# A change to a kernel

A Trainium2 kernel in Tile. Each change is traced through the code before it is run; then its result is given, and at the end why.

## The inputs

From the reference program:

~~~python
D_MODEL = 1024
BATCH = 1
SEQ = 128
DEPTH = 2
DEC_BATCH = 1
DEC_SEQ = 512
PAST_LEN = 128
GRID_W = 64
HEAD_DIM = 64
NA_HEADS = 4
NA_WIN_R = 8
NA_WIN_C = 16
MLA_HEADS = 4
MLA_NOPE = 64
MLA_ROPE = 32
MLA_V = 64
MLA_Q_RANK = 192
MLA_KV_RANK = 128
SWA_HEADS = 4
SWA_KV_HEADS = 2
SWA_WINDOW = 128
SWA_BLOCK = 128
POOL_WINDOWS = (2, 4, 8, 16)
POOL_GROUP = 64
N_POOL = len(POOL_WINDOWS)
POOL_WIDTH = N_POOL * POOL_GROUP
BRANCH_W = 256
N_BRANCH = 4
D_FF = 2752
CONV_W = 3
Q_BLOCK = 128
ROPE_BASE = 10000.0
EPS = 1e-6
NEG_INF = -1e30
ATT_SCALE = HEAD_DIM ** -0.5
MLA_SCALE = (MLA_NOPE + MLA_ROPE) ** -0.5
IN_A = 3 * NA_HEADS * HEAD_DIM
IN_B = MLA_Q_RANK + MLA_KV_RANK + MLA_ROPE
IN_C = (SWA_HEADS + 2 * SWA_KV_HEADS) * HEAD_DIM
IN_D = POOL_WIDTH
IN_DIM = IN_A + IN_B + IN_C + IN_D
kernel_name = 'hybrid_diffusion_prefix_trunk_step'
~~~

The reference program's inputs, by name, type and shape:

~~~text
x_prompt: float32 [1, 128, 1024]
x_sample: float32 [1, 512, 1024]
cache_na_k: float32 [1, 2, 128, 4, 64]
cache_na_v: float32 [1, 2, 128, 4, 64]
cache_mla_ckv: float32 [1, 2, 128, 128]
cache_mla_krope: float32 [1, 2, 128, 32]
cache_swa_k: float32 [1, 2, 128, 2, 64]
cache_swa_v: float32 [1, 2, 128, 2, 64]
c: float32 [1, 1024]
c_ctx: float32 [1024]
w_mod: float32 [2, 1024, 6144]
b_mod: float32 [2, 6144]
g_attn_pre: float32 [2, 1024]
g_attn_post: float32 [2, 1024]
g_ffn_pre: float32 [2, 1024]
g_ffn_post: float32 [2, 1024]
w_in: float32 [2, 1024, 1888]
w_gate: float32 [2, 1024, 4096]
b_gate: float32 [2, 4096]
na_rpb: float32 [2, 4, 15, 31]
mla_q_norm: float32 [2, 192]
mla_w_uq: float32 [2, 192, 384]
mla_kv_norm: float32 [2, 128]
mla_w_ukv: float32 [2, 128, 512]
swa_sink: float32 [2, 4]
pool_w: float32 [2, 4, 64, 64]
pool_scale: float32 [2, 256]
w_branch: float32 [2, 4, 256, 1024]
w_out: float32 [2, 1024, 1024]
ffn_w_up: float32 [2, 1024, 5504]
ffn_conv: float32 [2, 3, 5504]
ffn_w_down: float32 [2, 2752, 1024]
~~~

## The kernel

This version passes the check below. Parts that the changes do not touch are left out, as marked.

~~~python
import numpy as np
import concourse.bacc as bacc
import concourse.bass as bass
import concourse.tile as tile
from concourse import mybir
from concourse.bass_utils import run_bass_kernel_spmd
F32 = mybir.dt.float32
F32R = mybir.dt.float32r
AF = mybir.ActivationFunctionType
ALU = mybir.AluOpType
PSUM = bass.MemoryType.PSUM
DRAM = bass.MemoryType.DRAM
AX = mybir.AxisListType.X
D = 1024
# ... lines 15 to 17 left out
TOK = 640
# ... lines 19 to 21 left out
MLA_SCALE = 96.0 ** -0.5
# ... lines 23 to 33 left out
C_ID, C_J, C_COSC, C_SINC, C_COSB, C_SINB, C_WIN, C_TP, C_TN, C_COR, C_INV = np.cumsum(
    [0, 128, 128, 256, 256, 128, 128, 64, 128, 128, 32]).tolist()
C_N = C_INV + 2
def constants():
# ... lines 38 to 42 left out
    def rope(half, pos):
        inv = f(10000.0) ** (-np.arange(half, dtype=f) / f(half))
        ang = pos.astype(f)[:, None] * inv.astype(f)[None, :]
        return np.cos(ang).astype(f), np.sin(ang).astype(f)
    t = np.arange(512)
    for half, c0, s0 in ((16, C_COSC, C_SINC), (8, C_COSB, C_SINB)):
        cr, sr = rope(half, t // 64)
        cc, sc = rope(half, t % 64)
        cos = np.concatenate([cr, cr, cc, cc], 1)
        sin = np.concatenate([-sr, sr, -sc, sc], 1)
        w = 4 * half
        for tab, o in ((cos, c0), (sin, s0)):
# ... lines 55 to 58 left out
    out[:, C_WIN:C_WIN + 64] = np.where((w >= start) & (w < start + 16), 0.0, NEG)
    i, j = p[:, None], p[None, :]
    out[:, C_TP:C_TP + 128] = np.where(j >= i, 0.0, NEG)
    out[:, C_TN:C_TN + 128] = np.where(j <= i, 0.0, NEG)
    for tile_i in range(2):
        for g in range(2):
            win = (2, 4, 8, 16)[tile_i * 2 + g]
            rows = slice(64 * g, 64 * g + 64)
# ... lines 67 to 76 left out
class Kernel:
    def __init__(self, nc, tc, i, o, cst, depth=DEPTH):
        self.nc, self.tc, self.i, self.o, self.depth = nc, tc, i, o, depth
        self.cst_dram = cst
        self.uid = 0
    def pool(self, name, bufs=1, space=None, side=None):
# ... lines 83 to 87 left out
        return self.tc.tile_pool(name=name, bufs=bufs, reuse_waits="tile", **kw)
    def t(self, pool, shape, tag, dt=F32, bufs=None):
        self.uid += 1
        kw = {} if bufs is None else {'bufs': bufs}
        return pool.tile(list(shape), dt, tag=tag, name=f"{tag}_{self.uid}", **kw)
    def ps(self, tag):
        return self.t(self.psp, [128, 512], tag, bufs=PSB[tag])
    def unit(self, src, a, b):
        nc = self.nc
        n = a * b
# ... lines 98 to 104 stand in the diff
    def split(self, hi, lo, src, scale=None):
        nc = self.nc
        if scale is None:
            nc.scalar.copy(hi, src)
            nc.vector.tensor_tensor(out=lo, in0=src, in1=hi.bitcast(F32), op=ALU.subtract)
        else:
            nc.scalar.mul(hi, src, scale)
            nc.vector.scalar_tensor_tensor(out=lo, in0=src, scalar=scale, in1=hi.bitcast(F32),
                                           op0=ALU.mult, op1=ALU.subtract)
    def row(self, n):
        return self.t(self.st, [128, 128], "row", bufs=1)[:n]
    def transpose(self, out, in_, ident):
        self.nc.tensor.transpose(out, in_, ident)
    def run(self):
        nc, tc = self.nc, self.tc
        from contextlib import ExitStack
        with ExitStack() as es:
            es.enter_context(nc.allow_low_precision("operands split exactly into two float32r parts"))
            self.psp = es.enter_context(self.pool("psum", space=PSUM))
            self.cp = es.enter_context(self.pool("const"))
            self.st = es.enter_context(self.pool("stat"))
# ... lines 126 to 129 left out
            self.cst = self.t(self.cp, [128, C_N], "cst")
            nc.scalar.dma_start(out=self.cst, in_=self.cst_dram)
            self.ident = self.cst[:, C_ID:C_ID + 128]
            self.J = self.cst[:, C_J:C_J + 128]
# ... lines 134 to 136 left out
            self.xin.append(self.i['x_prompt'][0])
            self.hT = self.t(self.hp, [128, 2, KT, TOK], "hT", F32R)
            self.acc = self.t(self.hp, [128, KT * TOK], "acc")
# ... lines 140 to 144 left out
            with self.pool("start", bufs=8) as sp:
# ... lines 146 to 149 left out
                for t in range(NT):
                    if t:
                        nc.sync.dma_start(out=x[:, t, :], in_=self.xin[t])
                    junk = self.t(self.hp, [128, 2, 1280], "yx", bufs=2)[:, 0, :D]
# ... lines 154 to 159 left out
    def cond(self):
# ... lines 161 to 165 left out
        nc.scalar.activation(th, rows, AF.Tanh, scale=0.5)
        nc.vector.scalar_tensor_tensor(out=th, in0=th, scalar=1.0, in1=rows, op0=ALU.add, op1=ALU.mult)
        ps = self.ps("tr")
        self.transpose(ps[:, :16], th, self.ident[:16, :16])
        self.sc = self.t(self.cp, [128, KT, 2], "silu_c")
        nc.vector.tensor_scalar(self.sc, ps[:, :16].rearrange("p (s k) -> p k s", s=2), 0.5, None,
                                op0=ALU.mult)
    def params(self, l):
        nc, i = self.nc, self.i
        L = {'l': l}
# ... lines 176 to 185 left out
        ps = self.ps("tr")
# ... lines 187 to 196 left out
        sink = self.t(self.cp, [128, 4], f"sink{l}")
# ... lines 198 to 219 left out
            ps = self.ps("tr")
# ... lines 221 to 223 left out
    def mod_units(self, l, start=None):
        nc, i = self.nc, self.i
        L = self.lay[l]
        for b in range(3):
            ps = self.ps("py")
            for k in range(KT):
                w = self.t(self.wp if start is None or b else start, [128, 2048], "w")
                nc.sync.dma_start(out=w, in_=i['w_mod'][l, 128 * k:128 * k + 128, b * 2048:b * 2048 + 2048])
                for g in range(4):
                    nc.tensor.matmul(ps[32 * g:32 * g + 2, :], lhsT=self.sc[:, k, :],
                                     rhs=w[:, 512 * g:512 * g + 512], start=k == 0, stop=k == KT - 1,
                                     tile_position=(0, 32 * g))
# ... lines 236 to 238 left out
    def mod_rows(self, l, b, ps, start):
        nc = self.nc
        L = self.lay[l]
# ... lines 242 to 254 left out
        tr = self.ps("tr")
        for k in range(4):
            self.transpose(tr[:, 128 * k:128 * k + 128], rows[:, 128 * k:128 * k + 128], self.ident)
        tv = tr.rearrange("p (b g r) -> p g b r", b=4, g=4)
# ... lines 259 to 268 left out
    def mod_gate(self, l, half):
        nc, i = self.nc, self.i
        L = self.lay[l]
# ... lines 272 to 275 left out
        bias = i['b_mod'][l, (3 * half + 2) * D:(3 * half + 3) * D].rearrange("(k p) -> k p", p=128)
# ... lines 277 to 292 left out
        nc.scalar.activation(junk, xt, AF.Square, accum_out=ss)
        r = self.rstd(ss, D)
        nc.vector.tensor_scalar(y, xt, r, None, op0=ALU.mult)
    def modulate(self, t, y, f, L, half):
# ... lines 297 to 300 left out
        for q in range(2):
            ps = self.ps("tr")
            pv = ps.rearrange("p (k n) -> p k n", k=4)
# ... lines 304 to 327 left out
    def nat(self, ps, t, units, n, c0=0):
# ... lines 329 to 333 left out
        for hi, lo in units:
            for a in range(hi.shape[1]):
# ... lines 336 to 338 left out
                nc.tensor.matmul(ps, lhsT=hT[:, 1, kk, c], rhs=hi[:, a, c0:c0 + n], start=False, stop=last)
# ... lines 340 to 348 left out
    def sweep(self, weights_outer, parts, offs):
        nc = self.nc
        n = len(parts)
        def step(ps, q, o):
            lh, ll, hi, lo = parts[q]
            c = slice(o, o + 128)
# ... lines 355 to 357 left out
        if weights_outer:
            pss = [self.ps("mm" if t < 3 else "sc") for t in range(NT)]
# ... lines 360 to 365 left out
                ps = self.ps("mm")
# ... lines 367 to 369 left out
    def win(self, l, c0, n, a):
        src = self.i['w_in'][l, :, c0:c0 + n].rearrange("(k p) n -> p k n", p=128)
        return [self.unit(src[:, a * u:a * u + a, :], a, n) for u in range(KT // a)]
    def attention_phase(self, l, mod, units):
        nc, i, tc = self.nc, self.i, self.tc
        L = self.lay[l]
# ... lines 376 to 378 left out
        with self.pool("att_r", side="right") as ap:
            self.ap, self.lp = ap, lp
            C = self.proj_c(l, units)
            yD = self.mixer_d(l)
            A = self.proj_a(l)
# ... lines 384 to 388 left out
            with tc.issue_after(self.anchor):
                self.taps(l)
                if l + 1 < self.depth:
                    self.lay.append(self.params(l + 1))
            left.__exit__(None, None, None)
            self.gates(l, 0, yA, mod, (0, 0, 0, 0, 0, 1, 2, 2))
            left = self.pool("out_l", side="left")
            lp = left.__enter__()
            self.mT = self.t(lp, [128, 2, KT, TOK], "mT", F32R)
            self.gates(l, 1, yB, mod, (2, 2, 2, 2, 1, 1, 1, 0), last=True)
            if l == 0:
                for half in range(2):
                    self.mod_gate(l, half)
        with self.pool("out_r", side="right") as rp:
# ... lines 403 to 418 stand in the diff
            cos = cos.unsqueeze(1).to_broadcast([128, 2, 2, w])
        else:
            o3, t3, x3 = [v.rearrange("p (h d) -> p h d", d=w) for v in (out, tmp, x)]
            cos = cos.to_broadcast([128, heads, w])
        nc.vector.tensor_tensor(out=o3, in0=x3, in1=cos, op=ALU.mult)
        sin = self.cst[:, sin0 + t * w:sin0 + t * w + w].rearrange("p (a b d) -> p a b d", a=2, b=2)
        t4 = tmp.rearrange("p (h a b d) -> p h a b d", a=2, b=2, d=half)
        x4 = x.rearrange("p (h a b d) -> p h a b d", a=2, b=2, d=half)
        for b in range(2):
            nc.vector.tensor_tensor(out=t4[:, :, :, b, :], in0=x4[:, :, :, 1 - b, :],
                                    in1=sin[:, :, b, :].unsqueeze(1).to_broadcast([128, heads, 2, half]), op=ALU.mult)
        nc.vector.tensor_tensor(out=o3, in0=o3, in1=t3, op=ALU.add)
    def units_c(self, l):
        return self.win(l, NC0, 256, 4), self.win(l, NC0 + 256, 256, 4)
    def proj_c(self, l, units):
        nc, i, lp = self.nc, self.i, self.lp
        q_u, kv_u = units
        B = self.t(lp, [128, 3328], "cb")
        qT = B[:, 0:1280].rearrange("p (a n) -> p a n", a=2)
        kT = B[:, 1280:2176]
        v = B[:, 2176:2944].rearrange("p (k n) -> p k n", k=6)
        ck = self.stage()
        nc.scalar.dma_start(out=ck[:, :128], in_=i['cache_swa_k'][0, l].rearrange("t h d -> t (h d)"))
        nc.scalar.dma_start(out=v[:, 0, :], in_=i['cache_swa_v'][0, l].rearrange("t h d -> t (h d)"))
        for t in range(NT):
            pq, pk = self.ps("mm"), self.ps("mm")
            self.nat(pq[:, :256], t, q_u, 256)
# ... lines 446 to 453 stand in the diff
            nc.scalar.copy(v[:, 1 + t, :], pk[:, 128:256])
            tr = self.ps("tr")
            tv = tr.rearrange("p (k n) -> p k n", k=4)
            for k in range(3):
                self.transpose(tv[:, k, :], s[:, 128 * k:128 * k + 128], self.ident)
            nc.vector.tensor_scalar(qT[:, :, 128 * t:128 * t + 128], tv[:, 0:2, :], 0.125, None, op0=ALU.mult)
            o = 128 + 128 * t if t < 4 else 768
            nc.scalar.copy(kT[:, o:o + 128], tv[:, 2, :])
            if t == 4:
                nc.scalar.dma_start(out=self.o[6][0, l].rearrange("t h d -> t (h d)"), in_=s[:, 256:384])
                nc.scalar.dma_start(out=self.o[7][0, l].rearrange("t h d -> t (h d)"), in_=v[:, 5, :])
        tr = self.ps("tr")
        self.transpose(tr[:, :128], ck[:, :128], self.ident)
        self.anchor = nc.scalar.copy(kT[:, 0:128], tr[:, :128]).ins
        nc.vector.tensor_copy(kT[:, 640:768], tr[:, :128])
        return qT, kT, v
    def proj_a(self, l):
        nc, i, lp = self.nc, self.i, self.lp
        S = self.t(lp, [128, 17 * 256], "slab", bufs=2)
        qT = S[:, 0:1280].rearrange("p (a n) -> p a n", a=2)
        kT = S[:, 1280:2816].rearrange("p (a n) -> p a n", a=2)
# ... lines 475 to 477 left out
        ck = self.stage()
        nc.scalar.dma_start(out=ck[:, :256], in_=i['cache_na_k'][0, l].rearrange("t h d -> t (h d)"))
        nc.scalar.dma_start(out=v[:, 5, :], in_=i['cache_na_v'][0, l].rearrange("t h d -> t (h d)"))
        for t in range(NT):
            pv = self.ps("mm")
            self.nat(pv[:, :256], t, v_u, 256)
            nc.scalar.copy(v[:, t, :], pv[:, :256])
        nc.scalar.dma_start(out=self.o[3][0, l].rearrange("t h d -> t (h d)"), in_=v[:, 4, :])
        for t in range(NT):
            pq = self.ps("mm")
            self.nat(pq[:, :256], t, q_u, 256)
            s = self.stage()
            nc.scalar.copy(s[:, :256], pq[:, :256])
            tr = self.ps("tr")
            tv = tr.rearrange("p (k n) -> p k n", k=4)
            for k in range(2):
                self.transpose(tv[:, k, :], s[:, 128 * k:128 * k + 128], self.J if t < 4 else self.ident)
            nc.vector.tensor_scalar(qT[:, :, 128 * t:128 * t + 128], tv[:, 0:2, :], 0.125, None, op0=ALU.mult)
        for m in range(2):
            u = self.win(l, 256 + 128 * m, 128, 8)[0]
            for o, n in CH:
                pk = self.ps("mm")
                self.tposed(pk[:, :n], u, (o, n))
                nc.scalar.copy(kT[:, m, o:o + n], pk[:, :n])
        tr = self.ps("tr")
        for m in range(2):
            self.transpose(tr[:, 128 * m:128 * m + 128], ck[:, 128 * m:128 * m + 128], self.ident)
            self.transpose(tr[:, 256 + 128 * m:384 + 128 * m], kT[:, m, 512:640], self.ident)
        nc.scalar.copy(kT[:, :, 640:768], tr[:, :256].rearrange("p (a n) -> p a n", a=2))
        s = self.stage()
        nc.vector.tensor_copy(s[:, :256], tr[:, 256:512])
        nc.scalar.dma_start(out=self.o[2][0, l].rearrange("t h d -> t (h d)"), in_=s[:, :256])
        return qT, kT, v
    def mixer_d(self, l):
        nc, i, lp = self.nc, self.i, self.lp
        L = self.lay[l]
        S = self.t(lp, [128, 17 * 256], "slab", bufs=2)
# ... lines 515 to 524 left out
        for m in range(2):
# ... lines 526 to 529 left out
            pk = self.ps("mm")
            self.tposed(pk[:, :384], u, CH[0])
            nc.scalar.copy(x[:, 8:392], pk[:, :384])
            pk = self.ps("mm")
            self.tposed(pk[:, :256], u, CH[1])
            nc.scalar.copy(x[:, 392:520], pk[:, :128])
            nc.scalar.copy(x[:, 528:656], pk[:, 128:256])
            def add(out, a, j0, j1, dm, dpl, p0=0):
                nc.vector.tensor_tensor(out=out[p0:, j0:j1], in0=a[p0:, j0 - dm:j1 - dm],
                                        in1=a[p0:, j0 + dpl:j1 + dpl], op=ALU.add)
            if m == 0:
                add(sa, x, 1, 664, 1, 0)
                add(sb, sa, 2, 663, 1, 1, 64)
                nc.scalar.copy(sb[0:64, 8:656], sa[0:64, 8:656])
                s = sb
            else:
                add(sa, x, 1, 664, 1, 0)
                add(sb, sa, 2, 663, 1, 1)
                add(sa, sb, 4, 661, 2, 2)
                add(sb, sa, 8, 657, 4, 4, 64)
                nc.scalar.copy(sb[0:64, 8:656], sa[0:64, 8:656])
                s = sb
            for o, st, k in ((8, 520, 0), (512, 136, 8)):
                for e in range(2):
                    v = s[:, o + st * e:o + st * e + 8]
                    nc.vector.tensor_tensor(out=v, in0=v, in1=self.cst[:, C_COR + 16 * m + k:C_COR + 16 * m + k + 8],
                                            op=ALU.mult)
            nc.vector.scalar_tensor_tensor(out=dl[m], in0=s[:, 8:656], scalar=self.cst[:, C_INV + m:C_INV + m + 1],
                                           in1=x[:, 8:656], op0=ALU.mult, op1=ALU.subtract)
            sc = L['pscale'][:, m:m + 1]
            for o, n, d0 in ((0, 512, 0), (512, 128, 520)):
                pk = self.ps("sc")
                nc.tensor.matmul(pk[:, :n], lhsT=pw[:, m, :], rhs=dl[m][:, d0:d0 + n], start=True, stop=True)
                nc.scalar.activation(y[:, 0, m, o:o + n], pk[:, :n], AF.Copy, scale=sc)
# ... lines 564 to 602 stand in the diff
        nm, den = self.stat(nh, "nm"), self.stat(nh, "den")
        for g in groups:
            sc = self.ps("sc").rearrange("p (h n) -> p h n", h=4)
            for j, h in enumerate(g):
                sv[h] = sc[:, j, :]
                nc.tensor.matmul(sv[h], lhsT=q_of(h), rhs=k_of(h), start=True, stop=True)
            nc.vector.tensor_reduce(nm[:, g[0]:g[-1] + 1:max(1, g[-1] - g[0])], sc[:, :len(g), :], axis=AX, op=ALU.max,
                                    negate=sink is None)
        if sink is not None:
            nc.vector.tensor_tensor(out=nm, in0=nm, in1=sink, op=ALU.max)
# ... lines 613 to 634 stand in the diff
        nc.vector.tensor_tensor(out=e, in0=sink, in1=nm, op=ALU.add)
        nc.scalar.activation(e, e, AF.Exp)
        nc.vector.tensor_tensor(out=den, in0=den, in1=e, op=ALU.add)
    def att_c(self, l, C):
        nc = self.nc
        qT, kT, v = C
        L = self.lay[l]
        sink = L['sink']
        y = self.new_y()
# ... lines 644 to 676 stand in the diff
        nc.gpsimd.memset(z, 0.0)
        nc.scalar.dma_start(out=z[:, 48:79], in_=i['na_rpb'][l].rearrange("h r c -> (h r) c"))
# ... lines 679 to 693 stand in the diff
        qT, kT, v = A
        with self.tc.issue_after(self.anchor):
            zd = self.bias_tables(l)
# ... lines 697 to 735 stand in the diff
        L = self.lay[l]
        B = self.t(lp, [128, 3328], "cb")
        cqT = B[:96, 0:1280].rearrange("p (a n) -> p a n", a=2)
        ckT = B[:, 1280:2048]
        krT = B[96:128, 0:768]
        wq = B[:96, 2048:2816].rearrange("p (a n) -> p a n", a=2)
        wkv = B[:, 2816:3328]
        nc.scalar.dma_start(out=wq, in_=i['mla_w_uq'][l].rearrange("(a p) n -> p a n", p=96))
        for q in range(2):
            nc.scalar.dma_start(out=wkv[:, 256 * q:256 * q + 256].rearrange("p (h d) -> p h d", h=4),
# ... lines 746 to 750 left out
        for t in range(NT + 1):
            s = self.stage()
            ss = self.stat(2, "ss2")
            junk = self.t(self.ap, [128, TOK], "P", bufs=2)
            if t < NT:
                pb = self.ps("mm")
                self.nat(pb[:, :352], t, units, 352)
                src = pb
                nc.scalar.activation(junk[:, :192], pb[:, :192], AF.Square, scale=192.0 ** -0.5, accum_out=ss[:, 0:1])
            else:
                src = self.t(self.ap, [128, TOK], "P", bufs=2)
                nc.scalar.dma_start(out=src[:, 192:320], in_=i['cache_mla_ckv'][0, l])
                nc.scalar.dma_start(out=src[:, 320:352], in_=i['cache_mla_krope'][0, l])
                nc.gpsimd.memset(ss[:, 0:1], 1.0)
            nc.scalar.activation(junk[:, 192:320], src[:, 192:320], AF.Square, scale=128.0 ** -0.5,
                                 accum_out=ss[:, 1:2])
            r = self.rstd(ss, 1.0)
            if t < NT:
# ... lines 769 to 775 stand in the diff
                raw = self.t(self.ap, [128, TOK], "P", bufs=2)
                nc.scalar.copy(raw[:, :160], src[:, 192:352])
                nc.scalar.dma_start(out=self.o[4][0, l], in_=raw[:, :128])
                nc.scalar.dma_start(out=self.o[5][0, l], in_=raw[:, 128:160])
            tr = self.ps("tr")
            tv = tr.rearrange("p (k n) -> p k n", k=4)
            c = slice(128 * t, 128 * t + 128)
            self.transpose(tv[:, 0, :], s[:, 192:320], self.ident)
            self.transpose(tv[:, 1, :], s[:, 224:352], self.ident)
            if t < NT:
                for a in range(2):
                    self.transpose(tv[:96, 2 + a, :], s[:, 96 * a:96 * a + 96], self.ident)
                nc.scalar.copy(cqT[:, :, c], tv[:96, 2:4, :])
            nc.scalar.copy(ckT[:, c], tv[:, 0, :])
            nc.vector.tensor_copy(krT[:, c], tv[96:128, 1, :])
        y = self.new_y()
        vB = None
        for g in range(2):
            S = self.t(lp, [128, 17 * 256], "slab", bufs=2)
            qT = S[:96, 0:1280].rearrange("p (a n) -> p a n", a=2)
            kT = S[:96, 1280:2816].rearrange("p (a n) -> p a n", a=2)
            if g == 0:
                vB = S[:, 2816:4352].rearrange("p (k n) -> p k n", k=6)
                for k in range(6):
                    pk = self.ps("sc")
                    nc.tensor.matmul(pk[:, :256], lhsT=ckT[:, 128 * k:128 * k + 128], rhs=wkv[:, 256:512],
                                     start=True, stop=True)
                    self.anchor = nc.scalar.copy(vB[:, k, :], pk[:, :256]).ins
            for o, n in ((0, 512), (512, 256)):
                pk = self.ps("sc")
                nc.tensor.matmul(pk[:, :n], lhsT=wkv[:, 128 * g:128 * g + 128], rhs=ckT[:, o:o + n], start=True, stop=True)
                nc.scalar.copy(kT[0:64, 0, o:o + n], pk[0:64, :n])
                nc.vector.tensor_copy(kT[0:64, 1, o:o + n], pk[64:128, :n])
            nc.vector.tensor_copy(out=kT[64:96], in_=krT.unsqueeze(1).to_broadcast([32, 2, 768]))
            for t in range(NT):
                pk = self.ps("sc")
                for a in range(2):
                    nc.tensor.matmul(pk[:, :192], lhsT=cqT[:, a, 128 * t:128 * t + 128], rhs=wq[:, a, 192 * g:192 * g + 192],
                                     start=a == 0, stop=a == 1)
                s = self.stage()
                nc.scalar.copy(s[:, :192], pk[:, :192])
                if t < 4:
                    rp = self.stage()
# ... lines 819 to 837 stand in the diff
                    nc.tensor.matmul(s0, lhsT=q, rhs=kT[:, h, 0:512], start=True, stop=True)
                    nc.tensor.matmul(s1[:, :128], lhsT=q, rhs=kT[:, h, 640:768], start=True, stop=True)
                    m2, nm = self.stat(2, "m2"), self.stat(1, "nm1")
# ... lines 841 to 860 stand in the diff
                    next(fill, None)
            u = self.unit(i['w_gate'][l, :, br * D + 128 * m:br * D + 128 * m + 128].rearrange("(k p) n -> p k n", p=128),
                          KT, 128)
            for o, n in CH:
                pg = self.ps("mm")
                self.tposed(pg[:, :n], u, (o, n))
                th = self.t(self.ap, [128, 384], "th", bufs=2)
                nc.scalar.activation(th[:, :n], pg[:, :n], AF.Tanh, scale=0.5, bias=L['bh'][:, 8 * br + m:8 * br + m + 1])
                pb = self.ps("mm")
                cs = slice(o, o + n)
                ms = slice(128 * m, 128 * m + 128)
                for a in range(2):
                    hi, lo = wb[a]
# ... lines 874 to 877 left out
                if first:
                    nc.vector.scalar_tensor_tensor(out=mg, in0=th[:, :n], scalar=1.0, in1=pb[:, :n], op0=ALU.add,
                                                   op1=ALU.mult)
                else:
                    nc.vector.scalar_tensor_tensor(out=th[:, :n], in0=th[:, :n], scalar=1.0, in1=pb[:, :n],
                                                   op0=ALU.add, op1=ALU.mult)
                    nc.vector.tensor_tensor(out=mg, in0=mg, in1=th[:, :n], op=ALU.add)
                if last:
                    self.split(self.mT[:, 0, m, cs], self.mT[:, 1, m, cs], mg, 0.5)
    def chain(self, x, src, r, dst):
        nc = self.nc
        nc.vector.scalar_tensor_tensor(out=x[:, 0, :D], in0=src, scalar=r, in1=x[:, 0, :D], op0=ALU.mult, op1=ALU.add)
        nc.scalar.dma_start(out=dst, in_=x[:, 0, :D])
    def out_phase(self, l, rp):
        nc, i = self.nc, self.i
        L = self.lay[l]
        G = self.gains(l, 0, rp, "gain", 512, 4)
        yb = self.acc[:, :NT * D].rearrange("p (t n) -> p t n", t=NT)
        ss = self.t(self.st, [128, NT, 2], "fss")
        x_src = self.xin if l == 0 else self.lay[l - 1]['x2']
        for half in range(2):
            units = [self.unit(i['w_out'][l, 256 * u:256 * u + 256, 512 * half:512 * half + 512].rearrange(
                "(a p) n -> p a n", p=128), 2, 512) for u in range(4)]
            hs = slice(512 * half, 512 * half + 512)
# ... lines 902 to 904 left out
            for t, ps in enumerate(pss):
                Gt = G[0 if t < 4 else 1][half]
                junk = self.t(rp, [128, 512], "junk", bufs=2)
                nc.scalar.activation(junk, ps, AF.Square, accum_out=ss[:, t, half:half + 1])
                nc.vector.tensor_tensor(out=yb[:, t, hs], in0=ps, in1=Gt, op=ALU.mult)
                if half == 1:
                    s1 = self.stat(1, "ss")
                    nc.gpsimd.tensor_tensor(out=s1, in0=ss[:, t, 0:1], in1=ss[:, t, 1:2], op=ALU.add)
                    r = self.rstd(s1, D)
                    x = self.t(self.hp, [128, 2, 1280], "yx", bufs=2)
                    nc.scalar.dma_start(out=x[:, 0, :D], in_=x_src[t])
                    self.chain(x, yb[:, t, :], r, L['x1'][t])
                    self.prenorm(t, x, L, 1)
    def ffn_phase(self, l):
        nc, i = self.nc, self.i
        L = self.lay[l]
# ... lines 921 to 944 left out
        for _ in mod:
# ... lines 946 to 952 left out
    def up_pair(self, l, ks):
        nc, i = self.nc, self.i
        L = self.lay[l]
# ... lines 956 to 970 left out
                ps = self.ps("mm")
# ... lines 972 to 1003 left out
    def unit_pair(self, w):
        nc = self.nc
        raw = self.t(self.rawp, [128, 1024], "raw", bufs=2)
        rv = raw.rearrange("p (a b) -> p a b", b=128)
# ... lines 1008 to 1013 left out
    def down(self, l, g, f0, gts):
        nc, i = self.nc, self.i
        L = self.lay[l]
# ... lines 1017 to 1022 left out
        for half in range(2):
            hs = slice(512 * half, 512 * half + 512)
# ... lines 1025 to 1038 left out
            for t, ps in enumerate(pss):
# ... lines 1040 to 1050 left out
                if half == 1:
                    s1 = self.stat(1, "ss")
# ... lines 1053 to 1061 left out
        raw = self.t(self.rawp, [128, 1024], "raw", bufs=2)
# ... lines 1063 to 1069 left out
def build(nc, tc, ins, outs, cst, depth=DEPTH):
# ... lines 1071 to 1073 left out
def kernel(**inputs):
# ... lines 1075 to 1080 left out
    cst = constants()
# ... lines 1082 to 1088 left out
~~~

## The check

Each version is built for the chip and then run in the instruction-level simulator with its race detector on. The run must end, and the outputs must be finite and agree with the reference within bounds. A version can fail by a data race, a semaphore race, a deadlock, NaN or inf, wrong values, a read of memory that it has not written, or a refusal by the build. The simulator fills memory that was never written with NaN and refuses most reads of bytes that still belong to an earlier tile. Tile gives a tile its slot at its first write; tiles of one tag take their slots in the order in which the code first writes them, while other ready work may be reordered; a deadlock over slots is found when the kernel is built. The race detector takes semaphore waits and drains, with what follows from them, as order. Queue order serves between TensorE's matmuls and transposes, except in the row-tile case below; on another engine it does not order a compute instruction's write after an earlier compute instruction's read, whatever the distance. It also counts as data races, when nothing orders them, two engines on one PSUM bank and 32-partition quadrant, reads included; two matmuls from different row tiles of one tiling mode into one bank and quadrant; and two Pool instructions in which different Q7 cores both read or both write the same 16 partitions, the cores being counted from each operand's start partition. A wait on an engine's compute instruction covers its earlier compute instructions. Most reads of SBUF or PSUM bytes last written under another tensor's name are refused, padding included.

## Change 1, to the kernel above

~~~diff
--- before.py
+++ after.py
@@ -98,7 +98,11 @@
         raw = self.t(self.rawp, [128, 1024], "raw", bufs=2)
         rv = raw[:, :n].rearrange("p (a b) -> p a b", b=b)
         w = self.t(self.wp, [128, 2, 1024], "w", F32R)
-        nc.sync.dma_start(out=rv, in_=src)
+        if isinstance(src, list):
+            for j, x in enumerate(src):
+                nc.sync.dma_start(out=rv[64 * j:64 * j + 64], in_=x)
+        else:
+            nc.sync.dma_start(out=rv, in_=src)
         self.split(w[:, 0, :n], w[:, 1, :n], raw[:, :n])
         v = w[:, :, :n].rearrange("p s (a b) -> p s a b", b=b)
         return v[:, 0], v[:, 1]
@@ -403,16 +407,15 @@
             self.out_phase(l, rp)
         left.__exit__(None, None, None)
     def stage(self, n=384):
-        return self.t(self.ap, [128, 384], "stg", bufs=3)
+        return self.t(self.ap, [128, 384], "stg", bufs=2)
     def new_y(self):
         return self.t(self.hp, [128, 2, 2, TOK], "yx", F32R, bufs=2)
     def pair_order(self, x):
         return x.rearrange("p (b a d) -> p a b d", a=2, b=2)
-    def rope(self, out, x, heads, half, t, cos0, sin0, paired=False):
+    def rope(self, out, x, heads, half, t, cos0, sin0, tmp, paired=False):
         nc = self.nc
         w = 4 * half
         cos = self.cst[:, cos0 + t * w:cos0 + t * w + w].unsqueeze(1)
-        tmp = self.stage()[:, :heads * w]
         if paired:
             o3, t3 = self.pair_order(out), tmp.rearrange("p (a b d) -> p a b d", a=2, b=2)
             x3 = x.rearrange("p (a b d) -> p a b d", a=2, b=2)
@@ -446,8 +449,9 @@
             self.nat(pk[:, :256], t, kv_u, 256)
             s = self.stage()
             if t < 4:
-                self.rope(s[:, :256], pq[:, :256], 4, 16, t, C_COSC, C_SINC, paired=True)
-                self.rope(s[:, 256:384], pk[:, :128], 2, 16, t, C_COSC, C_SINC)
+                tmp = self.stage()
+                self.rope(s[:, :256], pq[:, :256], 4, 16, t, C_COSC, C_SINC, tmp[:, :256], paired=True)
+                self.rope(s[:, 256:384], pk[:, :128], 2, 16, t, C_COSC, C_SINC, tmp[:, 256:384])
             else:
                 nc.scalar.copy(self.pair_order(s[:, :256]), pq[:, :256].rearrange("p (a b d) -> p a b d", a=2, b=2))
                 nc.vector.tensor_copy(s[:, 256:384], pk[:, :128])
@@ -564,39 +568,32 @@
                 nc.vector.scalar_tensor_tensor(out=y[:, 1, m, o:o + n], in0=pk[:, :n], scalar=sc,
                                                in1=y[:, 0, m, o:o + n].bitcast(F32), op0=ALU.mult, op1=ALU.subtract)
         return y
-    def pv(self, P, blocks, vs, out):
+    def attend(self, P, rc, blocks, v_of, py, perm):
         nc = self.nc
         n = len(blocks)
-        pt = self.t(self.ap, [128, 5, 128], "pt", bufs=2)
-        for g in range(0, n, 4):
-            m = min(4, n - g)
-            tr = self.ps("tr")
-            tv = tr.rearrange("p (k n) -> p k n", k=4)
+        m = min(4, n)
+        for j in range(2):
+            nc.vector.tensor_scalar(P[j][:, :128 * n], P[j][:, :128 * n], rc[:, j:j + 1], None, op0=ALU.mult)
+        pt = self.t(self.ap, [128, 2, 5, 128], "pt", bufs=1)
+        for j in range(2):
+            tv = self.ps("tr").rearrange("p (k n) -> p k n", k=4)
             for k in range(m):
-                b = blocks[g + k]
-                self.transpose(tv[:, k, :], P[:, 128 * b:128 * b + 128], self.ident)
-            e = nc.scalar.copy if g == 0 else nc.vector.tensor_copy
-            e(pt[:, g:g + m, :], tv[:, :m, :])
+                self.transpose(tv[:, k, :], P[j][:, 128 * k:128 * k + 128], perm)
+            (nc.vector.tensor_copy if j else nc.scalar.copy)(pt[:, j, :m, :], tv[:, :m, :])
+        if n > 4:
+            tv = self.ps("tr").rearrange("p (k n) -> p k n", k=4)
+            for j in range(2):
+                self.transpose(tv[:, j, :], P[j][:, 512:640], perm)
+            nc.scalar.copy(pt[:, :, 4, :], tv[:, :2, :])
         for k in range(n):
-            nc.tensor.matmul(out, lhsT=pt[:, k, :], rhs=vs[k], start=k == 0, stop=k == n - 1)
-    def finish(self, py, den, nh, t, y, k0, perm):
-        nc = self.nc
-        rc = self.t(self.st, [128, nh], "rc", bufs=3)
-        nc.vector.reciprocal(rc, den)
-        yn = self.t(self.ap, [128, 512], "yn", bufs=1)[:, :64 * nh]
-        nc.vector.tensor_tensor(out=yn.rearrange("p (h d) -> p h d", d=64),
-                                in0=py[:, :64 * nh].rearrange("p (h d) -> p h d", d=64),
-                                in1=rc.unsqueeze(2).to_broadcast([128, nh, 64]), op=ALU.mult)
-        tr = self.ps("tr")
-        m = nh // 2
-        tv = tr[:, :128 * m].rearrange("p (k n) -> p k n", k=m)
-        for k in range(m):
-            self.transpose(tv[:, k, :], yn[:, 128 * k:128 * k + 128], perm)
-        c = slice(128 * t, 128 * t + 128)
-        self.split(y[:, 0, k0:k0 + m, c], y[:, 1, k0:k0 + m, c], tv)
+            for j in range(2):
+                nc.tensor.matmul(py[64 * j:64 * j + 64, :], lhsT=v_of(j, blocks[k]), rhs=pt[:, j, k, :], start=k == 0,
+                                 stop=k == n - 1, tile_position=(0, 64 * j))
+    def probs(self):
+        return self.t(self.ap, [128, TOK], "P", bufs=2)
     def stat(self, n, tag):
         return self.t(self.st, [128, n], tag, bufs=3)
-    def ctx_heads(self, q_of, k_of, v_of, groups, scale, sink, y, k0):
+    def ctx_heads(self, q_of, k_of, v_of, groups, place, scale, sink, y, k0):
         nc = self.nc
         nh = sum(len(g) for g in groups)
         sv = {}
@@ -613,22 +610,28 @@
             nc.vector.tensor_scalar(nm, nm, -1.0, None, op0=ALU.mult)
         elif scale != 1.0:
             nc.vector.tensor_scalar(nm, nm, scale, None, op0=ALU.mult)
-        P = self.t(self.ap, [128, TOK], "P", bufs=2)
+        P = self.probs()
+        pv = P[:, :128 * nh].rearrange("p (h n) -> p h n", h=nh)
         for h in range(nh):
-            nc.scalar.activation(P[:, 128 * h:128 * h + 128], sv[h], AF.Exp, bias=nm[:, h:h + 1], scale=scale,
+            nc.scalar.activation(pv[:, h, :], sv[h], AF.Exp, bias=nm[:, h:h + 1], scale=scale,
                                  accum_out=den[:, h:h + 1])
         if sink is not None:
             self.sink_den(den, nm, sink, nh)
-        tr = self.ps("tr")
-        tv = tr.rearrange("p (k n) -> p k n", k=4)
+        rc = self.stat(nh, "rc")
+        nc.vector.reciprocal(rc, den)
+        nc.vector.tensor_tensor(out=pv, in0=pv, in1=rc.unsqueeze(2).to_broadcast([128, nh, 128]), op=ALU.mult)
+        tv = self.ps("tr").rearrange("p (k n) -> p k n", k=4)
         for h in range(nh):
-            self.transpose(tv[:, h, :], P[:, 128 * h:128 * h + 128], self.ident)
-        pt = self.t(self.ap, [128, 5, 128], "pt", bufs=2)
+            self.transpose(tv[:, h, :], pv[:, h, :], self.ident)
+        pt = self.t(self.ap, [128, 2, 5, 128], "pt", bufs=1).rearrange("p a b n -> p (a b) n")
         nc.scalar.copy(pt[:, :nh, :], tv[:, :nh, :])
-        py = self.ps("py")
-        for h in range(nh):
-            nc.tensor.matmul(py[:, 64 * h:64 * h + 64], lhsT=pt[:, h, :], rhs=v_of(h), start=True, stop=True)
-        self.finish(py, den, nh, 4, y, k0, self.ident)
+        m = nh // 2
+        py = self.ps("py")[:, :128 * m].rearrange("p (a n) -> p a n", a=m)
+        for h in sorted(range(nh), key=place):
+            a, j = place(h)
+            nc.tensor.matmul(py[64 * j:64 * j + 64, a, :], lhsT=v_of(h), rhs=pt[:, h, :], start=True, stop=True,
+                             tile_position=(0, 64 * j))
+        self.split(y[:, 0, k0:k0 + m, 512:640], y[:, 1, k0:k0 + m, 512:640], py)
     def sink_den(self, den, nm, sink, nh):
         nc = self.nc
         e = self.stat(nh, "se")
@@ -644,33 +647,37 @@
         spans = ((0, 384), (0, 512), (256, 512), (384, 384))
         vblk = ((0, 1, 2), (0, 1, 2, 3), (2, 3, 4, 0), (3, 4, 0))
         masks = (((256, 1),), ((128, 0), (384, 1)), ((0, 0), (256, 1)), ((0, 0),))
-        self.ctx_heads(lambda h: self._qc(qT, h, 4), lambda h: kT[64 * (h // 2):64 * (h // 2) + 64, 768:896],
-                       lambda h: v[:, 5, 64 * (h // 2):64 * (h // 2) + 64], ((0, 1), (2, 3)), 1.0,
-                       sink, y, 0)
-        for t in range(4):
-            k0, n = spans[t]
+        qc = lambda h, t: qT[64 * (h // 2):64 * (h // 2) + 64, h % 2, 128 * t:128 * t + 128]
+        self.ctx_heads(lambda h: qc(h, 4), lambda h: kT[64 * (h // 2):64 * (h // 2) + 64, 768:896],
+                       lambda h: v[:, 5, 64 * (h // 2):64 * (h // 2) + 64], ((0, 1), (2, 3)),
+                       lambda h: (h % 2, h // 2), 1.0, sink, y, 0)
+        for a in range(2):
+            sk = sink[:, a::2]
             py = self.ps("py")
-            nm, den = self.stat(4, "nm"), self.stat(4, "den")
-            Ps = []
-            for h in range(4):
-                b = 64 * (h // 2)
-                sc = self.ps("sc")
-                nc.tensor.matmul(sc[:, :n], lhsT=self._qc(qT, h, t), rhs=kT[b:b + 64, k0:k0 + n], start=True, stop=True)
-                for o, w in masks[t]:
-                    c0 = C_TN if w else C_TP
-                    nc.vector.tensor_tensor(out=sc[:, o:o + 128], in0=sc[:, o:o + 128],
-                                            in1=self.cst[:, c0:c0 + 128], op=ALU.add)
-                nc.vector.tensor_reduce(nm[:, h:h + 1], sc[:, :n], axis=AX, op=ALU.max)
-                nc.vector.tensor_scalar(nm[:, h:h + 1], nm[:, h:h + 1], sink[:, h:h + 1], -1.0, op0=ALU.max,
-                                        op1=ALU.mult)
-                P = self.t(self.ap, [128, TOK], "P", bufs=2)
-                nc.scalar.activation(P[:, :n], sc[:, :n], AF.Exp, bias=nm[:, h:h + 1], accum_out=den[:, h:h + 1])
-                self.pv(P, range(n // 128), [v[:, q, b:b + 64] for q in vblk[t]], py[:, 64 * h:64 * h + 64])
-            self.sink_den(den, nm, sink, 4)
-            self.finish(py, den, 4, t, y, 0, self.ident)
+            for t in range(4):
+                k0, n = spans[t]
+                nm, den, rc = self.stat(2, "nm"), self.stat(2, "den"), self.stat(2, "rc")
+                scs = [self.ps("sc") for _ in range(2)]
+                P = []
+                for j in range(2):
+                    nc.tensor.matmul(scs[j][:, :n], lhsT=qc(a + 2 * j, t), rhs=kT[64 * j:64 * j + 64, k0:k0 + n],
+                                     start=True, stop=True)
+                for j, sc in enumerate(scs):
+                    for o, w in masks[t]:
+                        c0 = C_TN if w else C_TP
+                        nc.vector.tensor_tensor(out=sc[:, o:o + 128], in0=sc[:, o:o + 128],
+                                                in1=self.cst[:, c0:c0 + 128], op=ALU.add)
+                    nc.vector.tensor_reduce(nm[:, j:j + 1], sc[:, :n], axis=AX, op=ALU.max)
+                    nc.vector.tensor_scalar(nm[:, j:j + 1], nm[:, j:j + 1], sk[:, j:j + 1], -1.0, op0=ALU.max,
+                                            op1=ALU.mult)
+                    P.append(self.probs())
+                    nc.scalar.activation(P[j][:, :n], sc[:, :n], AF.Exp, bias=nm[:, j:j + 1], accum_out=den[:, j:j + 1])
+                self.sink_den(den, nm, sk, 2)
+                nc.vector.reciprocal(rc, den)
+                self.attend(P, rc, vblk[t], lambda j, b: v[:, b, 64 * j:64 * j + 64], py[:, 128 * t:128 * t + 128],
+                            self.ident)
+            self.split(y[:, 0, a, :512], y[:, 1, a, :512], py)
         return y
-    def _qc(self, qT, h, t):
-        return qT[64 * (h // 2):64 * (h // 2) + 64, h % 2, 128 * t:128 * t + 128]
     def bias_tables(self, l):
         nc, i = self.nc, self.i
         z = self.row(60)
@@ -679,15 +686,16 @@
         zd = self.t(self.dp, [4, 15, 128], f"zd{l}")
         nc.scalar.dma_start(out=zd.rearrange("h r c -> (h r) c"), in_=z)
         return zd
-    def bias(self, zd, h):
-        nc = self.nc
-        T = self.t(self.ap, [128, 14, 64], "T", bufs=1)
-        for g in range(2):
-            base = zd[h, 1 - g:15 - g, 0:64]
-            src = bass.AP(base.tensor, base.offset, [[1, 64], [128, 14], [1, 64]])
-            nc.scalar.dma_start(out=T[64 * g:64 * g + 64], in_=src)
+    def bias(self, zd, g):
+        nc = self.nc
+        T = self.t(self.ap, [128, 28, 64], "T", bufs=1)
+        for j in range(2):
+            for e in range(2):
+                base = zd[2 * g + j, 1 - e:15 - e, 0:64]
+                src = bass.AP(base.tensor, base.offset, [[1, 64], [128, 14], [1, 64]])
+                nc.scalar.dma_start(out=T[64 * e:64 * e + 64, 14 * j:14 * j + 14, :], in_=src)
         nc.vector.tensor_tensor(out=T, in0=T,
-                                in1=self.cst[:, C_WIN:C_WIN + 64].unsqueeze(1).to_broadcast([128, 14, 64]), op=ALU.add)
+                                in1=self.cst[:, C_WIN:C_WIN + 64].unsqueeze(1).to_broadcast([128, 28, 64]), op=ALU.add)
         return T
     def att_a(self, l, A):
         nc = self.nc
@@ -697,39 +705,36 @@
         y = self.new_y()
         hs = lambda h: slice(64 * (h % 2), 64 * (h % 2) + 64)
         self.ctx_heads(lambda h: qT[hs(h), h // 2, 512:640], lambda h: kT[hs(h), h // 2, 512:640],
-                       lambda h: v[:, 4, 64 * h:64 * h + 64], ((0, 2), (1, 3)), 1.0, None, y, 0)
+                       lambda h: v[:, 4, 64 * h:64 * h + 64], ((0, 2), (1, 3)), lambda h: (h // 2, h % 2), 1.0,
+                       None, y, 0)
         for g in range(2):
-            yns = self.t(self.ap, [128, 512], "yn", bufs=1)
-            for h in (2 * g, 2 * g + 1):
-                T = self.bias(zd, h)
-                for t in range(4):
-                    q = qT[hs(h), g, 128 * t:128 * t + 128]
-                    s0, s1 = self.ps("sc"), self.ps("sc")
-                    nc.tensor.matmul(s0, lhsT=q, rhs=kT[hs(h), g, 0:512], start=True, stop=True)
-                    nc.tensor.matmul(s1[:, :128], lhsT=q, rhs=kT[hs(h), g, 640:768], start=True, stop=True)
-                    m0, nm = self.stat(1, "m0"), self.stat(1, "nm1")
-                    P = self.t(self.ap, [128, TOK], "P", bufs=2)
-                    nc.vector.tensor_reduce(m0, s1[:, :128], axis=AX, op=ALU.max)
-                    nc.vector.tensor_tensor_reduce(
-                        out=P[:, :512], in0=s0, in1=T[:, 6 - 2 * t:14 - 2 * t, :].rearrange("p a b -> p (a b)"),
-                        scale=1.0, scalar=m0, op0=ALU.add, op1=ALU.max, accum_out=nm)
-                    nc.vector.tensor_scalar(nm, nm, -1.0, None, op0=ALU.mult)
-                    d = self.stat(2, "d2")
-                    nc.scalar.activation(P[:, :512], P[:, :512], AF.Exp, bias=nm, accum_out=d[:, 0:1])
-                    nc.scalar.activation(P[:, 512:640], s1[:, :128], AF.Exp, bias=nm, accum_out=d[:, 1:2])
-                    den = self.stat(1, "den1")
-                    nc.vector.tensor_tensor(out=den, in0=d[:, 0:1], in1=d[:, 1:2], op=ALU.add)
-                    py = self.ps("py")
-                    self.pv(P, range(5), [v[:, k, 64 * h:64 * h + 64] for k in (0, 1, 2, 3, 5)], py[:, :64])
-                    rc = self.stat(1, "rc1")
-                    nc.vector.reciprocal(rc, den)
-                    yn = yns[:, 128 * t:128 * t + 128]
-                    nc.vector.tensor_scalar(yn[:, 64 * (h % 2):64 * (h % 2) + 64], py[:, :64], rc, None, op0=ALU.mult)
-                    if h % 2 == 1:
-                        tr = self.ps("tr")
-                        self.transpose(tr[:, :128], yn, self.J)
-                        c = slice(128 * t, 128 * t + 128)
-                        self.split(y[:, 0, g, c], y[:, 1, g, c], tr[:, :128])
+            T = self.bias(zd, g)
+            py = self.ps("py")
+            for t in range(4):
+                nm, den, rc, m0 = self.stat(2, "nm"), self.stat(2, "den"), self.stat(2, "rc"), self.stat(2, "m0")
+                P = []
+                for k0, n in ((640, 128), (0, 512)):
+                    scs = [self.ps("sc")[:, :n] for _ in range(2)]
+                    for j, sc in enumerate(scs):
+                        nc.tensor.matmul(sc, lhsT=qT[hs(j), g, 128 * t:128 * t + 128], rhs=kT[hs(j), g, k0:k0 + n],
+                                         start=True, stop=True)
+                    for j, sc in enumerate(scs):
+                        if k0:
+                            P.append(self.probs())
+                            nc.vector.tensor_reduce(m0[:, j:j + 1], sc, axis=AX, op=ALU.max)
+                            nc.scalar.copy(P[j][:, 512:640], sc)
+                        else:
+                            o = 14 * j + 6 - 2 * t
+                            nc.vector.tensor_tensor_reduce(
+                                out=P[j][:, :512], in0=sc, in1=T[:, o:o + 8, :].rearrange("p a b -> p (a b)"),
+                                scale=1.0, scalar=m0[:, j:j + 1], op0=ALU.add, op1=ALU.max, accum_out=nm[:, j:j + 1])
+                nc.vector.tensor_scalar(nm, nm, -1.0, None, op0=ALU.mult)
+                for j in range(2):
+                    nc.scalar.activation(P[j], P[j], AF.Exp, bias=nm[:, j:j + 1], accum_out=den[:, j:j + 1])
+                nc.vector.reciprocal(rc, den)
+                self.attend(P, rc, (0, 1, 2, 3, 5), lambda j, b: v[:, b, 128 * g + 64 * j:128 * g + 64 * j + 64],
+                            py[:, 128 * t:128 * t + 128], self.J)
+            self.split(y[:, 0, g, :512], y[:, 1, g, :512], py)
         return y
     def att_b(self, l):
         nc, i, lp = self.nc, self.i, self.lp
@@ -769,7 +774,7 @@
                 nc.vector.tensor_scalar(s[:, :192], src[:, :192], r[:, 0:1], None, op0=ALU.mult)
             nc.vector.tensor_scalar(s[:, 192:320], src[:, 192:320], r[:, 1:2], None, op0=ALU.mult)
             if t < 4:
-                self.rope(s[:, 320:352], src[:, 320:352], 1, 8, t, C_COSB, C_SINB)
+                self.rope(s[:, 320:352], src[:, 320:352], 1, 8, t, C_COSB, C_SINB, s[:, 352:384])
             else:
                 nc.vector.tensor_copy(s[:, 320:352], src[:, 320:352])
             if t == 4:
@@ -819,19 +824,20 @@
                     x = s[:, :192].rearrange("p (h d) -> p h d", d=96)[:, :, 64:96]
                     xr = rp[:, 0:64].rearrange("p (h d) -> p h d", d=32)
                     nc.gpsimd.tensor_copy(out=xr, in_=x)
-                    self.rope(rp[:, 64:128], rp[:, 0:64], 2, 8, t, C_COSB, C_SINB)
+                    self.rope(rp[:, 64:128], rp[:, 0:64], 2, 8, t, C_COSB, C_SINB, rp[:, 128:192])
                     nc.gpsimd.tensor_copy(out=x, in_=rp[:, 64:128].rearrange("p (h d) -> p h d", d=32))
                 tr = self.ps("tr")
                 tv = tr.rearrange("p (k n) -> p k n", k=4)
                 for a in range(2):
                     self.transpose(tv[:96, a, :], s[:, 96 * a:96 * a + 96], self.ident)
                 nc.vector.tensor_copy(qT[:, :, 128 * t:128 * t + 128], tv[:96, 0:2, :])
-            self.ctx_heads(lambda h: qT[:, h, 512:640], lambda h: kT[:, h, 512:640],
-                           lambda h: vB[:, 4, 128 * g + 64 * h:128 * g + 64 * h + 64], ((0, 1),), MLA_SCALE, None, y, g)
+            vh = lambda j, b: vB[:, b, 128 * g + 64 * j:128 * g + 64 * j + 64]
+            self.ctx_heads(lambda h: qT[:, h, 512:640], lambda h: kT[:, h, 512:640], lambda h: vh(h, 4), ((0, 1),),
+                           lambda h: (0, h), MLA_SCALE, None, y, g)
+            py = self.ps("py")
             for t in range(4):
-                py = self.ps("py")
-                den = self.stat(2, "den")
-                d = self.stat(4, "d4")
+                den, rc, d = self.stat(2, "den"), self.stat(2, "rc"), self.stat(4, "d4")
+                P = []
                 for h in range(2):
                     q = qT[:, h, 128 * t:128 * t + 128]
                     s0, s1 = self.ps("sc"), self.ps("sc")
@@ -841,20 +847,25 @@
                     nc.vector.tensor_reduce(m2[:, 0:1], s0, axis=AX, op=ALU.max)
                     nc.vector.tensor_reduce(m2[:, 1:2], s1[:, :128], axis=AX, op=ALU.max)
                     nc.vector.tensor_scalar(nm, m2[:, 0:1], m2[:, 1:2], -MLA_SCALE, op0=ALU.max, op1=ALU.mult)
-                    P = self.t(self.ap, [128, TOK], "P", bufs=2)
-                    nc.scalar.activation(P[:, :512], s0, AF.Exp, bias=nm, scale=MLA_SCALE, accum_out=d[:, 2 * h:2 * h + 1])
-                    nc.scalar.activation(P[:, 512:640], s1[:, :128], AF.Exp, bias=nm, scale=MLA_SCALE,
+                    P.append(self.probs())
+                    nc.scalar.activation(P[h][:, :512], s0, AF.Exp, bias=nm, scale=MLA_SCALE,
+                                         accum_out=d[:, 2 * h:2 * h + 1])
+                    nc.scalar.activation(P[h][:, 512:640], s1[:, :128], AF.Exp, bias=nm, scale=MLA_SCALE,
                                          accum_out=d[:, 2 * h + 1:2 * h + 2])
-                    self.pv(P, range(5), [vB[:, k, 128 * g + 64 * h:128 * g + 64 * h + 64] for k in (0, 1, 2, 3, 5)],
-                            py[:, 64 * h:64 * h + 64])
                 d2 = d.rearrange("p (h s) -> p h s", s=2)
                 nc.vector.tensor_tensor(out=den, in0=d2[:, :, 0], in1=d2[:, :, 1], op=ALU.add)
-                self.finish(py, den, 2, t, y, g, self.ident)
+                nc.vector.reciprocal(rc, den)
+                self.attend(P, rc, (0, 1, 2, 3, 5), vh, py[:, 128 * t:128 * t + 128], self.ident)
+            self.split(y[:, 0, g, :512], y[:, 1, g, :512], py)
         return y
     def gates(self, l, br, y, fill=None, counts=(), first=False, last=False):
         nc, i = self.nc, self.i
         L = self.lay[l]
-        wb = [self.unit(i['w_branch'][l, br, 128 * a:128 * a + 128, :].unsqueeze(1), 1, D) for a in range(2)]
+        src = i['w_branch'][l, br]
+        if br == 2:
+            wb = [self.unit([src[64 * h:64 * h + 64, :].unsqueeze(1) for h in (a, a + 2)], 1, D) for a in range(2)]
+        else:
+            wb = [self.unit(src[128 * a:128 * a + 128, :].unsqueeze(1), 1, D) for a in range(2)]
         for m in range(KT):
             if fill is not None:
                 for _ in range(counts[m]):
~~~

### Trace

1. The hunks, in order.
   - `unit`: accepts a list and issues one DMA per 64-partition half of `raw`.
   - `stage`: tag "stg" goes from `bufs=3` to `bufs=2`. `rope` no longer takes its own stage tile and gets `tmp` from the caller.
   - `proj_c`: `tmp = self.stage()` for t < 4, split 0:256 and 256:384.
   - `pv` and `finish` are removed. `attend` is added, with "pt" `[128,2,5,128]` at one buffer. `probs` uses "P" with two.
   - `ctx_heads`: normalises P, then runs col-tiled matmuls into "py".
   - `att_c`: works on pairs of heads (a, a+2), with one "py" bank per a.
   - `bias`: "T" grows to 28×64. `att_a` handles pairs per g.
   - `att_b`: rope scratch comes from `s[:, 352:384]` and `rp[:, 128:192]`, with "py" per g.
   - `gates`: for branch 2, rows of `w_branch` are gathered by (a, a+2).

2. `unit` with a list. For a=0 the sources are heads 0 and 2, each `[64,1,1024]`. `rv` is `[128,1,1024]`, so `rv[0:64]` and `rv[64:128]` are filled completely. Only then does `split` read `raw[:, :1024]`. Every byte is written under the name `raw`, so this closes.

3. Stage slots in `proj_c`. The question is how many "stg" tiles are live at once there, now that two slots exist.
   - `ck = self.stage()` is written by `nc.scalar.dma_start(out=ck[:, :128], ...)` before the loop.
   - Its reader is `self.transpose(tr[:, :128], ck[:, :128], self.ident)`, after the loop over five t.
   - Trip t=0: `s = self.stage()`, then `tmp = self.stage()`.
   - First writes under "stg" therefore come in the order ck, s0, tmp0. Slot one goes to ck and slot two to s0, through `nc.vector.tensor_tensor(out=o3, ...)`.
   - The write of `t4`, a view of tmp0, needs a third slot.

4. Which slot could come free before tmp0's first write?
   - s0 is read by `self.transpose(tv[:, k, :], s[:, 128 * k:128 * k + 128], self.ident)` for k = 0..2. Columns 0:256 of s0 are finished only by `out=o3, in0=o3, in1=t3`, which reads tmp0. So s0 cannot be released before tmp0 exists.
   - ck is released only after its transpose, which depends on the ck DMA and on its own "tr" tile.

5. Could the scheduler bring ck's transpose forward, since its data is ready early? Its output is the first write of a "tr" tile that comes after the five "tr" tiles of t = 0..4. Tiles of one tag are first written in code order. The "tr" tile of t=0 is first written by the transpose of s0 columns 0:128, which waits for rope, which waits for tmp0. The ck transpose therefore cannot overtake, however many "tr" banks the unprinted `PSB` gives.

   The cycle is: tmp0 waits for a slot held by ck; ck waits for its transpose; that transpose waits behind tr(t=0); tr(t=0) waits for s0; s0 waits for tmp0.

6. Could ck's DMA be delayed so that s0 and tmp0 take the two slots? No: ck's write comes first in code among these "stg" writes, so it takes its slot first. Before the change the three tiles ck, s and the scratch inside `rope` fitted the three slots exactly. `rope`'s two calls each took a scratch then, and the first could be released before the second needed it. Now one tmp serves both calls, but the simultaneous count at t=0 is still three.

7. Other uses of "stg".
   - `proj_a` holds ck plus one s per trip: two. Its last s follows the ck transposes, and its first write is the copy from `tr`, so ck can be free by then.
   - `att_b`'s first loop holds one s. Its second holds s and rp: two, with scratch inside rp.
   - Widths: 2×32 = 64 for `rp[:, 128:192]` and 32 for `s[:, 352:384]`. Both are disjoint from the columns read.

   Only `proj_c` overruns.

8. Space in the "ap" pool, per partition. T grows by 14·64·4 = 3584 bytes. "yn" frees 2048 and one stg slot frees 1536, together 3584. "pt" was 2×2560 and is now 1×5120. The net change is 0, so no refusal for space arises from it.

9. Operand legality of the new matmuls. `py[64*j:64*j+64, ...]` with `tile_position=(0, 64*j)` has lhsT of 128 partitions and 64 columns, so the row tile starts at 0 and the column tile at the output's start partition. The Trainium skill's tensor engine page requires the tile position to match those starts, and it does. Both j share a row tile and write different quadrants of one bank, which is not the forbidden case of different row tiles.

10. Accumulation bits. In `attend` the k loop alternates j, and `start` at k=0 clears bits for that bank in two quadrants only. The PSUM page says zero regions are bank × written quadrants. Groups j=0 and j=1 do not meet, and the earlier t groups in the same bank are complete, with their data kept. This is sound.

11. `att_a` order of reads. `P[j][:, 512:640]` is written by the scalar copy in the k0=640 pass and `P[j][:, :512]` by `tensor_tensor_reduce` in the k0=0 pass; Exp over all 640 follows. m0 is written before it is read as scalar. The T offset for j=1, t=0 is 20..28, inside 28. For t=3, j=0 it is 0..8. "P" holds two live tiles in two slots, and the next t waits on the transposes.

12. Head order in `att_c`: row half j of y block a holds head a+2j, and the list in `gates` gathers heads a and a+2, so values agree.

13. Weighing. The slot cycle in `proj_c` holds on every schedule and appears in the first trip of layer 0, before the other changed attention code. No illegal operand was found that would stop the build earlier. The forecast is a deadlock over the "stg" slots, found when the kernel is built.

Verdict before the run: it deadlocks (chance of passing: 4 in 100).

### Result

The version deadlocked.

~~~text
DeadlockException: Deadlock detected!
Tile row_784_4413 (needed by I-4414, InstMemset from kernel.py::216) is waiting for a slot of tag 'row' of pool 'stat' (bufs=1); all of that tag's slots are held by row_330_2316.
Tile w_116_798 (needed by I-800, InstTensorCopy from kernel.py::112) is waiting for a slot of tag 'w' of pool 'w' (bufs=5); all of that tag's slots are held by w_110_721, w_38_190, w_40_195, w_42_200, w_44_205.
Tile raw_124_882 (needed by I-884, InstDMACopy from kernel.py::105) is waiting for a slot of tag 'raw' of pool 'raw' (bufs=2); all of that tag's slots are held by raw_115_797, raw_122_877.
Tile cb_526_3424 (needed by I-3425, InstDMACopy from kernel.py::748) is waiting for a slot of tag 'cb' of pool 'att_l' (bufs=1); all of that tag's slots are held by cb_80_375.
Tile stg_85_430 (needed by I-432, InstTensorTensor from kernel.py::431) is waiting for a slot of tag 'stg' of pool 'att_r' (bufs=2); all of that tag's slots are held by stg_81_376, stg_84_429.
Tile mm_88_447 (needed by I-472, InstMatmult from kernel.py::341) is waiting for a slot of tag 'mm' of pool 'psum' (bufs=3); all of that tag's slots are held by mm_82_379, mm_83_380, mm_87_446.
If the tiles on a line above must be live at the same time, raise bufs= for their tag or give some of them another tag.
  line 1096, in kernel: with tile.TileContext(nc) as tc:
~~~

## Trying a fix

Steps 3 to 5 found it: `stg_85_430` is tmp0, and the two "stg" slots are held by `stg_81_376`, which is ck, and `stg_84_429`, which is s0. Loading ck after the loop keeps `bufs=2`; a third buffer would cost 1536 bytes.

~~~diff
--- before.py
+++ after.py
@@ -441,6 +441,4 @@
         kT = B[:, 1280:2176]
         v = B[:, 2176:2944].rearrange("p (k n) -> p k n", k=6)
-        ck = self.stage()
-        nc.scalar.dma_start(out=ck[:, :128], in_=i['cache_swa_k'][0, l].rearrange("t h d -> t (h d)"))
         nc.scalar.dma_start(out=v[:, 0, :], in_=i['cache_swa_v'][0, l].rearrange("t h d -> t (h d)"))
         for t in range(NT):
@@ -468,4 +466,6 @@
                 nc.scalar.dma_start(out=self.o[7][0, l].rearrange("t h d -> t (h d)"), in_=v[:, 5, :])
         tr = self.ps("tr")
+        ck = self.stage()
+        nc.scalar.dma_start(out=ck[:, :128], in_=i['cache_swa_k'][0, l].rearrange("t h d -> t (h d)"))
         self.transpose(tr[:, :128], ck[:, :128], self.ident)
         self.anchor = nc.scalar.copy(kT[:, 0:128], tr[:, :128]).ins
~~~

In `proj_c` only s and tmp now overlap of necessity. At t = 4 there is no tmp, so ck can take a slot that trip 3 released. No space is added, and ck still feeds the same transpose. The remaining risk is a fault in the rewritten attention code that this early deadlock hid, such as a race on "py" or wrong head order; steps 9 to 12 make that unlikely. Chance of passing: 82 in 100.

The patched version passed the check.

The pass confirms that the late load of `ck` removes the wait with `bufs=2` kept; the patched version was not run on a chip. The patch cures the fault for the check. It gives up the early load of the cached keys, whose DMA now waits for a slot that the loop's trips release. Transposing `ck` before the loop is another place to mend, untested.

## Why change 1 failed

The rule that decides the case comes from the check's description: tiles of one tag are first written in code order, so a reader that writes a late "tr" tile cannot overtake the loop, however early its data arrives. Before the change, three slots held `ck`, `s` and rope's own scratch, and that third slot kept the loop moving. The other waiting lines of the message, "mm" included, are likely consequences.

On a chip. The build stops while the instructions are being ordered, so no program exists and nothing reaches a chip.

The trace in hindsight. The forecast was right, and steps 3 to 5 decided it. Recounted: 3584 bytes more for "T" against 2048 for "yn" and 1536 for "stg", with "pt" at 5120 either way; the offsets into "T" reach 28 of 28. Step 7's "Only `proj_c` overruns" crosses left-out lines in `proj_a` and `att_b`; the patched version, which keeps two "stg" slots and moves only the `ck` load in `proj_c`, supports it. That pass also settles, for the check, the open doubts on `tile_position`, the shared "py" bank and the gathered `w_branch` rows.

To carry over. When a change lowers `bufs=` for a tag, count for each caller the tiles live at once, including one written before a loop and read only after it. Then check whether the late reader can move forward, given the code-order first writes of the tag it writes into.
